# A change to a kernel

A Trainium2 kernel in raw Bass. Each change is traced through the code before it is run; then its result is given, and at the end why.

## The inputs

From the reference program:

~~~python
D_MODEL = 1024
BATCH = 1
SEQ = 2048
DEPTH = 1
DEC_BATCH = 8
DEC_SEQ = 16
PAST_LEN = 4096
CHUNK = 64
POOL_WINDOWS = (2, 4, 8, 16)
POOL_PAST = max(POOL_WINDOWS) - 1
POOL_WIDTH = D_MODEL // 4
POOL_GROUP = POOL_WIDTH // len(POOL_WINDOWS)
CONV_WIDTH = 3 * D_MODEL // 8
CONV_K = 31
SCONV_WIDTH = D_MODEL - POOL_WIDTH - CONV_WIDTH
SCONV_K = 3
MIX_WIDTH = POOL_WIDTH + CONV_WIDTH + SCONV_WIDTH
IN_WIDTH = POOL_WIDTH + 2 * CONV_WIDTH + 3 * SCONV_WIDTH
D_FF = -(-8 * D_MODEL // (3 * 256)) * 256
EPS = 1e-6
kernel_name = 'hybrid_pool_conv_streaming_step'
_drawn_inputs = setup_inputs
def setup_inputs(seed: int = 0) -> dict:
    key = jax.random.key(seed)
    ks = jax.random.split(key, 25)
    f32 = jnp.float32
    def nrm(k, shape, s):
        return jax.random.normal(k, shape, f32) * s
    D = D_MODEL
    return {
        'x_prompt': nrm(ks[0], (BATCH, SEQ, D), 1.0),
        'x_sample': nrm(ks[1], (DEC_BATCH, DEC_SEQ, D), 1.0),
        'c_prompt': nrm(ks[2], (BATCH, D), 1.0),
        'c_sample': nrm(ks[3], (DEC_BATCH, D), 1.0),
        'state_pool': nrm(ks[4], (DEPTH, DEC_BATCH, POOL_PAST, POOL_WIDTH), 1.0),
        'state_conv': nrm(ks[5], (DEPTH, DEC_BATCH, CONV_K - 1, CONV_WIDTH), 0.5),
        'state_sconv': nrm(ks[6], (DEPTH, DEC_BATCH, SCONV_K - 1, SCONV_WIDTH), 1.0),
        'w_ada': nrm(ks[7], (DEPTH, D, 6 * D), 0.5 * D ** -0.5),
        'b_ada': nrm(ks[8], (DEPTH, 6 * D), 0.02),
        'g_pre_mix': 1.0 + nrm(ks[9], (DEPTH, D), 0.05),
        'g_post_mix': 1.0 + nrm(ks[10], (DEPTH, D), 0.05),
        'g_pre_ffn': 1.0 + nrm(ks[11], (DEPTH, D), 0.05),
        'g_post_ffn': 1.0 + nrm(ks[12], (DEPTH, D), 0.05),
        'w_in': nrm(ks[13], (DEPTH, D, IN_WIDTH), D ** -0.5),
        'w_pool': nrm(ks[14], (DEPTH, len(POOL_WINDOWS), POOL_GROUP, POOL_GROUP), POOL_GROUP ** -0.5),
        's_pool': 1.0 + nrm(ks[15], (DEPTH, POOL_WIDTH), 0.05),
        'w_dw': nrm(ks[16], (DEPTH, CONV_K, CONV_WIDTH), CONV_K ** -0.5),
        'b_dw': nrm(ks[17], (DEPTH, CONV_WIDTH), 0.02),
        'ln_g': 1.0 + nrm(ks[18], (DEPTH, CONV_WIDTH), 0.05),
        'ln_b': nrm(ks[19], (DEPTH, CONV_WIDTH), 0.02),
        'w_sc': nrm(ks[20], (DEPTH, SCONV_K, SCONV_WIDTH), SCONV_K ** -0.5),
        'w_out': nrm(ks[21], (DEPTH, MIX_WIDTH, D), MIX_WIDTH ** -0.5),
        'w_gate': nrm(ks[22], (DEPTH, D, D_FF), D ** -0.5),
        'w_up': nrm(ks[23], (DEPTH, D, D_FF), D ** -0.5),
        'w_down': nrm(ks[24], (DEPTH, D_FF, D), D_FF ** -0.5),
    }
def setup_inputs(seed=0):
    import zlib
    import numpy as np
    out = dict(_drawn_inputs(seed))
    spreads = {}
    factors = {'g_post_mix': 3.474,
     'g_pre_ffn': 2.9,
     'g_post_ffn': 4.042,
     's_pool': 7.748,
     'b_dw': 8.0,
     'ln_g': 7.315,
     'ln_b': 37.401}
    for name, (base, spread) in spreads.items():
        noise = np.random.default_rng([zlib.crc32(name.encode()), seed]).standard_normal(out[name].shape)
        drawn = base * np.exp(spread * noise) if base else spread * noise
        out[name] = __import__('jax').numpy.asarray(drawn.astype(out[name].dtype))
    for name, factor in factors.items():
        out[name] = (out[name] * factor).astype(out[name].dtype)
    return out
~~~

## The kernel

This version passes the check below. Parts that the changes do not touch are left out, as marked.

~~~python
from contextlib import ExitStack
import concourse.bass as bass
from concourse import mybir
F32 = mybir.dt.float32
F32R = mybir.dt.float32r
BF16 = mybir.dt.bfloat16
ALU = mybir.AluOpType
ACT = mybir.ActivationFunctionType
P = 128
D = 1024
KD = D // P
T_SAMPLE, T_PROMPT = 128, 2048
SEQS, STEPS = 8, 16
TILES = (T_SAMPLE + T_PROMPT) // P
TB = 3
# ... lines 16 to 19 left out
N = TB * P
RUNS = NT[0] * P // STEPS
EPS = 1e-6
ALIGN, OPERAND = 64, 1024
ROWS = 1 + SEQS
C_PAD, STRIPS = 32, 4
BIAS = C_PAD * (STRIPS - 1) + ROWS
MOD_K = BIAS + 1
WINDOWS = (2, 4, 8, 16)
PAST = max(WINDOWS) - 1
NPOOL, NCONV, NSC = 2, 3, 3
TAPS, STAPS = 31, 3
HIST, SHIST = TAPS - 1, STAPS - 1
# ... lines 33 to 35 left out
NF = FF // P
ORDER = [("a", 0), ("g", 0), ("a", 1), ("g", 1), ("a", 2), ("g", 2), ("h", 0), ("c", 0), ("b", 0),
         ("h", 1), ("c", 1), ("b", 1), ("h", 2), ("c", 2), ("b", 2), ("x", 0), ("x", 1)]
NIN = len(ORDER)
# ... lines 40 to 43 left out
HIGH = {("h", 0): ("c", 0), ("h", 1): ("c", 1), ("h", 2): ("c", 2),
        ("a", 0): ("b", 1), ("a", 1): ("b", 2), ("a", 2): ("b", 0)}
NY1 = NPOOL + NSC
# ... lines 47 to 59 stand in the diff
        STREAM += [("in", c_ + 1, j_) for j_ in range(0 if c_ else EARLY, NIN)]
    if c_:
        STREAM += [("dn", c_ - 1, k_) for k_ in range(NF)]
    STREAM += [("gu", c_, m_, i_) for m_ in range(NF) for i_ in range(2)]
STREAM += [("dn", NB - 1, k_) for k_ in range(NF)]
TOTAL = len(STREAM)
UNIT = {key: n for n, key in enumerate(STREAM)}
SPLITS = []
for key_ in STREAM:
    SPLITS.append((SPLITS[-1] if SPLITS else 0) + (key_[0] != "ada"))
NORMS = [("M", 0), ("M", 1), ("F", 0)]
RES = [("mix", 0)]
for c_ in range(1, NB):
    if c_ + 1 < NB:
        NORMS.append(("M", c_ + 1))
    NORMS.append(("F", c_))
    RES += [("mix", c_), ("ffn", c_ - 1)]
# ... lines 77 to 88 stand in the diff
E_FOLD = E_CNT + NPOOL * PAST
E_END = E_FOLD + ROWS + 1
Q_G1, Q_G2, Q_SP, Q_WDW, Q_BDW, Q_LG, Q_LB, Q_WSC = 0, 8, 16, 18, 18 + 93, 114, 117, 120
# ... lines 92 to 94 left out
        self.sem, self.n = sem, 0
# ... lines 96 to 116 left out
def evac_count(b, j):
    return NIN * b + j + 1
def ff_count(b, m):
    return NF * b + m + 1
def stage(b, i):
    return 4 * b + i + 1
def build(nc, x_all, c_all, consts, consts_a, cols, gpost, b_ada, w_ada, w_mix, w_pool, w_gu, w_dn,
          st_pool, st_conv, st_sconv, y_all, o_pool_p, o_conv_p, o_sconv_p,
          o_pool_s, o_conv_s, o_sconv_s, x1_all):
    ctx = ExitStack()
    with ctx:
        def sb(name, shape, dt=F32, scope=ctx, align=ALIGN):
            return scope.enter_context(nc.sbuf_tensor(name, shape, dt, align_bytes=align))
# ... lines 130 to 135 stand in the diff
            raw = sb("raw", [P, RING, D], scope=under, align=OPERAND)
        wlo = sb("wlo", [P, RING, D], F32R, align=OPERAND)
        with ExitStack() as under:
            pr = sb("pr", [P, 15, N], scope=under, align=OPERAND)
        y_pr = sb("y_pr", [P, 15, N], F32R, align=OPERAND)
        with ExitStack() as under:
            wsum = sb("wsum", [P, 2, WSUM], scope=under, align=OPERAND)
        y_ws = sb("y_ws", [P, 2, WSUM], F32R, align=OPERAND)
        con = sb("con", [P, C_END])
        con_a = sb("con_a", [P, E_END])
        col = sb("col", [P, Q_END])
        shsc = sb("shsc", [P, 4, KD, ROWS])
        gate1 = sb("gate1", [P, D])
        gate2 = sb("gate2", [P, D])
# ... lines 150 to 163 left out
        with ExitStack() as under:
            mod = sb("mod", [MOD_K, 3, D], scope=under)
            xa_s = sb("xa_s", [P, NPOOL, SEQS, PAST + STEPS], scope=under)
            u_s = sb("u_s", [P, NCONV, RUNS, HIST + STEPS], scope=under)
            su_s = sb("su_s", [P, NSC, RUNS, SHIST + STEPS], scope=under)
# ... lines 169 to 173 left out
        g_hi = sb("g_hi", [P, G_RING, N], F32R, align=OPERAND)
        g_lo = sb("g_lo", [P, G_RING, N], F32R, align=OPERAND)
        ps = ctx.enter_context(nc.psum_tensor("ps", [P, 8, 512], F32))
        ident = con[:, C_ID:C_ID + P]
        eps = con[:, C_EPS:C_EPS + 1]
        ones = con_a[:, E_ONES:E_ONES + P]
        c_landed = sem("c_landed")
        const_landed = sem("const_landed")
        gpost_landed = sem("gpost_landed")
# ... lines 183 to 188 stand in the diff
        stored = sem("stored")
        states_stored = sem("states_stored")
        pad_zeroed = sem("pad_zeroed")
# ... lines 192 to 194 left out
        ada_read = sem("ada_read")
        cols_full = sem("cols_full")
        mod_ready = sem("mod_ready")
        gates_full = sem("gates_full")
        gates_made = sem("gates_made")
        w_hi = sem("w_hi")
        w_lo = sem("w_lo")
        w_used = sem("w_used")
# ... lines 203 to 210 left out
        evac_done = sem("evac_done")
# ... lines 212 to 214 left out
        stage_full = sem("stage_full")
        stage_read = sem("stage_read")
# ... lines 217 to 236 left out
        pool_step = sem("pool_step")
        x_v = x_all.rearrange("(n p) d -> p n d", p=P)
        x1_v = x1_all.rearrange("(n p) d -> p n d", p=P)
# ... lines 240 to 245 stand in the diff
            return pr[:, SLOT[kind] + j, :]
        def y_low(i):
            kind, j = Y[i]
# ... lines 249 to 256 left out
        def bank_pair(bank):
            return ps[:, bank:bank + 2, :].rearrange("p a n -> p (a n)")
# ... lines 259 to 262 left out
        def _(sp):
            def source(n):
                key = STREAM[n]
                if key[0] == "ada":
                    return w_ada[key[1]]
                if key[0] == "in":
                    return w_mix[key[2]]
                if key[0] == "out":
                    return w_mix[NIN + key[2]]
                if key[0] == "gu":
                    return w_gu[2 * key[2] + key[3]]
                return w_dn[key[2]]
            def load(*key):
# ... lines 276 to 281 stand in the diff
                    sp.dma_start(xt[:, t, :], x_v[:, T0[b] + t, :]).then_inc(x_landed, 16)
            def load_res(src, b):
                for t in range(NT[b]):
                    sp.dma_start(xr[:, t, :], src[:, T0[b] + t, :]).then_inc(res_landed, 16)
            def store(dst, kind, b):
                sp.wait_ge(res_tiles, res_all(RES.index((kind, b))))
                sp.dma_start(dst[:, T0[b]:T0[b] + NT[b], :], xr[:, 0:NT[b], :]).then_inc(stored, 16)
# ... lines 289 to 330 stand in the diff
                sp.wait_ge(pooled_ready, NPOOL * (b + 1))
                sp.wait_ge(yc_ready, NSC * (b + 1))
                n = NT[b] * P
                for src, dst in (((xa[:, :, n:n + PAST], o_pool_p), (u[:, :, n:n + HIST], o_conv_p),
                                  (su[:, :, n:n + SHIST], o_sconv_p)) if last else
                                 ((xa_s[:, :, :, :], o_pool_s), (u_s[:, :, 0:SEQS, :], o_conv_s),
                                  (su_s[:, :, 0:SEQS, :], o_sconv_s))):
                    sp.dma_start(dst, src).then_inc(states_stored, 16)
            for c in range(NB):
                for k in range(NMIX):
                    load("out", c, k)
                if c + 1 < NB:
                    for j in range(0 if c else EARLY, NIN):
# ... lines 344 to 348 left out
                        if j == 15 and c:
                            wait_stored("mix", c)
                            sp.wait_ge(xn_ready, norm("F", c) + 1)
                            load_res(x1_v, c - 1)
                if c:
                    for k in range(NF):
# ... lines 355 to 357 left out
                        if c == NB - 1 and k == 14:
                            wait_stored("mix", c)
                            sp.wait_ge(xn_ready, norm("F", c) + 1)
                            load_res(x1_v, c - 1)
                for m in range(NF):
                    for i in range(2):
                        load("gu", c, m, i)
                    if m == 4 and c + 2 < NB:
                        sp.wait_ge(t_full, KD * (norm("F", c) + 1))
                        if c:
                            sp.wait_ge(res_tiles, res_all(RES.index(("ffn", c - 1))))
# ... lines 369 to 371 left out
                    if m == 9:
                        if c:
                            wait_stored("ffn", c - 1)
                        else:
                            wait_stored("mix", 0)
                            sp.wait_ge(xn_ready, norm("F", 0) + 1)
# ... lines 378 to 383 left out
            for t in tile_order(r):
                sp.wait_ge(res_tiles, res_tile(r, t))
                sp.dma_start(y_v[:, T0[NB - 1] + t, :], xr[:, t, :]).then_inc(stored, 16)
            sp.wait_ge(states_stored, 16 * 6)
            sp.wait_ge(stored, 16 * (len(RES) - 1 + NT[NB - 1]))
        @block.tensor
        def _(pe):
            def mm(out, lhsT, rhs, start, stop):
                return nc.tensor.matmul(out, lhsT, rhs, start=start, stop=stop, skip_group_check=True)
            def wait_split(n):
# ... lines 394 to 417 stand in the diff
                        o = (i * KD + k) * (ROWS + 1)
# ... lines 419 to 428 stand in the diff
                    pe.wait_ge(xn_ready, q + 1)
                if k >= 2:
                    pe.wait_ge(t_read, KD * q + k - 1)
                for t in range(NT[NORMS[q][1]]):
                    last = nc.tensor.transpose(ps[:, k % 2, t * P:(t + 1) * P], xt[:, t, k * P:(k + 1) * P], ident)
                last.then_inc(t_full, 1)
            def by_columns(n, out, q, w, wait_h):
                s = n % RING
                w_h, w_l = chan(whi[:, s, :]), chan(wlo[:, s, :])
                for k in range(KD):
# ... lines 439 to 442 left out
                    last = mm(out, w_l[:, k, :], h_hi[:, k, 0:w], False, k == KD - 1)
                last.then_inc(w_used, 1)
            def project(b, j):
                n, q, w = UNIT["in", b, j], norm("M", b), NT[b] * P
                if j >= 2:
                    pe.wait_ge(evac_done, evac_count(b, j - 2))
                elif b == 1:
                    pe.wait_ge(t_read, KD * (q + 1))
                else:
                    pe.wait_ge(t_read, KD * q + KD - 1 + j)
                wait_split(n)
                by_columns(n, ps[:, j % 2, 0:w], q, w, j == 0)
            def by_rows(r, tiles, units, before=None):
                for t in tiles:
                    for n, high, low, first, end, parts, count in units:
                        s, c, bank = n % RING, slice(t * P, (t + 1) * P), sum_bank(r, t)
                        if first and before is not None:
                            before(t)
                        if t == tiles[0]:
                            pe.wait_ge(parts, count)
                            wait_split(n)
                        for st, mv, one, two in ((high, whi, first, False), (high, wlo, False, False),
                                                 (low, whi, False, end)):
                            for h in range(2):
                                w = slice(512 * h, 512 * h + 512)
                                last = mm(ps[:, bank + h, :], st[:, c], mv[:, s, w], one, two)
                        if t == tiles[-1]:
                            last.then_inc(w_used, 1)
                        elif end and r == len(RES) - 1:
# ... lines 472 to 482 stand in the diff
                    elif c == NB - 1 and t == 0:
                        pe.wait_ge(silu_ready, ff_count(c - 1, NF - 2))
                        pe.wait_ge(g_ready, ff_count(c - 1, NF - 2))
                by_rows(r, range(NT[c]), [(n, y_high(k), y_low(k), k == 0, k == NMIX - 1, y_lo_ready, NMIX * c + k + 1)],
                        before)
            def down(b, ks):
                r, units = RES.index(("ffn", b)), []
                for k in ks:
                    at = NF * b + k
                    units.append((UNIT["dn", b, k], g_hi[:, at % G_RING, :], g_lo[:, at % G_RING, :], k == 0, k == NF - 1,
# ... lines 493 to 500 left out
            def gate_up(b, m):
                q, w = norm("F", b), NT[b] * P
                for i in range(2):
# ... lines 504 to 508 left out
                    elif i == 0:
                        pe.wait_ge(mix_read, res_tile(RES.index(("ffn", b - 1)), NT[b - 1] - 1) if b else res_all(0))
                    wait_split(n)
                    by_columns(n, ps[:, gu_bank(m, i), 0:w], q, w, m == 0 and i == 0)
            def statistics(b, i):
                w = NT[b] * P
                out = ps[:, 2 + i, 0:w]
                if i < NPOOL:
# ... lines 517 to 523 stand in the diff
                    pe.wait_ge(z_summed, b)
                    last = mm(out, ones, pslot("g", 2)[:, 0:w], True, True)
                elif b:
                    pe.wait_ge(zsq_summed, b)
                    last = mm(out, ones, pslot("b", 0)[:, 0:w], True, True)
                elif i == 2:
                    pe.wait_ge(z_ready, NCONV * (b + 1))
                    for j in range(NCONV):
                        last = mm(out, ones, pslot("a", j)[:, 0:w], j == 0, j == NCONV - 1)
                else:
                    pe.wait_ge(zsq_ready, NCONV * (b + 1))
                    for j in range(NCONV):
# ... lines 536 to 583 stand in the diff
                    if 0 < c < NB - 1:
                        for ch in CHUNKS_AFTER.get(k, []):
                            if ch == 0:
                                pe.wait_ge(silu_ready, ff_count(c - 1, NF - 2))
                                pe.wait_ge(g_ready, ff_count(c - 1, NF - 2))
                            transposes(norm("M", c + 1), ch)
# ... lines 590 to 595 stand in the diff
                        transposes(norm("F", 0), ch)
                else:
                    for k in range(NF):
                        if c < NB - 1 or k >= G_RING:
                            down(c - 1, [k])
                        elif k == 0:
                            down(c - 1, range(G_RING))
                        ch = (k - 6) // 2
                        if k >= 6 and k % 2 == 0 and ch < KD:
                            if ch == 0 and c + 1 < NB:
                                pe.wait_ge(evac_done, evac_count(c + 1, NIN - 1))
# ... lines 607 to 619 left out
        def _(act):
            own = Steps(act_step)
            def high(n):
                s = n % RING
                act.wait_ge(w_landed[s], landed(n))
                nc.scalar.activation(whi[:, s, :], raw[:, s, :], ACT.Copy).then_inc(w_hi, 1)
            def ahead(*key):
                n = UNIT[key] + LEAD
                if n < TOTAL and STREAM[n][0] != "ada":
                    high(n)
            def x_square(q, t):
                kind, b = NORMS[q]
                if kind == "M":
                    if t == 0:
                        act.wait_ge(x_landed, 16 * (loads_before_norm(q) + NT[b]))
                    src = xt[:, t, :]
                else:
                    act.wait_ge(res_tiles, res_tile(RES.index(("mix", b)), t))
                    src = xr[:, t, :]
# ... lines 639 to 643 left out
            def x_normalise(q, t):
# ... lines 645 to 649 left out
                src = xt if kind == "M" else xr
# ... lines 651 to 653 left out
            def mix_squares(kind, b):
                r = RES.index((kind, b))
                for i, t in enumerate(tile_order(r)):
                    if r == len(RES) - 1 and i < NT[b] - 1:
                        act.wait_ge(tile_done, i + 1)
                    else:
                        act.wait_ge(w_used, UNIT[("out", b, NMIX - 1) if kind == "mix" else ("dn", b, NF - 1)] + 1)
# ... lines 661 to 664 left out
            def modulate(q, k):
                kind, b = NORMS[q]
                ph, w, c0 = int(kind == "F"), NT[b] * P, P if b == 0 else 0
                if k == 0:
                    act.wait_ge(mod_ready, 2 + 2 * ph)
                act.wait_ge(t_full, KD * q + k + 1)
                if KD * q + k >= 2:
                    act.wait_ge(h_lo_ready, KD * q + k - 1)
                if b == 0:
                    act.wait_ge(sample_mod, KD * ph + k + 1)
                nc.scalar.activation(h_f[:, k % 2, c0:w], ps[:, k % 2, c0:w], ACT.Identity,
                                     scale=shsc[:, 2 * ph + 1, k, 0:1], bias=shsc[:, 2 * ph, k, 0:1])\
                    .then_inc(t_read, 1)
            def h_split(q, k):
                w = NT[NORMS[q][1]] * P
                act.wait_ge(t_read, KD * q + k + 1)
                nc.scalar.activation(h_hi[:, k, 0:w], h_f[:, k % 2, 0:w], ACT.Copy).then_inc(h_hi_ready, 1)
            def evacuate(b, j):
                kind, c = ORDER[j]
                w = NT[b] * P
                act.wait_ge(w_used, UNIT["in", b, j] + 1)
                src = ps[:, j % 2, 0:w]
                if kind != "x":
                    dst = early[:, j, :] if b == 1 and j < EARLY else pslot(kind, c)[:, 0:w]
                    i = nc.scalar.activation(dst, src, ACT.Sigmoid if kind == "g" else ACT.Copy)
                elif b == 0:
                    act.wait_ge(state_landed, 48)
                    own.step(nc.scalar.activation(
                        xa_s[:, c, :, PAST:], src[:, 0:P].rearrange("p (s t) -> p s t", s=SEQS), ACT.Copy))
                    i = nc.scalar.activation(xa[:, c, PAST:PAST + w - P], src[:, P:], ACT.Copy)
                else:
                    i = nc.scalar.activation(xa[:, c, PAST:PAST + w], src, ACT.Copy)
                i.then_inc(evac_done, 1)
            def pooled_out(b, c):
                w = NT[b] * P
                act.wait_ge(stage_full, stage(b, c))
                nc.scalar.activation(pslot("g", c)[:, 0:w], ps[:, 2 + c, 0:w], ACT.Copy,
                                     scale=col[:, Q_SP + c:Q_SP + c + 1]).then_inc(stage_read, 1)
            def mean_out(b):
                w = NT[b] * P
                act.wait_ge(stage_full, stage(b, 2))
                nc.scalar.activation(pslot("g", 2)[:, 0:w], ps[:, 4, 0:w], ACT.Copy, scale=1.0 / (NCONV * P))\
                    .then_inc(stage_read, 1)
# ... lines 708 to 712 left out
            def var_out(b):
                w = NT[b] * P
                act.wait_ge(stage_full, stage(b, 3))
                r, v = pslot("b", 0)[:, 0:w], pslot("g", 2)[:, 0:w]
                nc.scalar.activation(v, ps[:, 5, 0:w], ACT.Identity, scale=1.0 / (NCONV * P), bias=eps)\
                    .then_inc(stage_read, 1)
                act.wait_ge(stage_read, stage(b, 3))
# ... lines 720 to 722 left out
            def y_split(b, i):
                kind, c = Y[i]
                w = NT[b] * P
                if kind == "g":
                    act.wait_ge(stage_read, stage(b, c))
# ... lines 728 to 732 left out
                nc.scalar.activation(y_high(i)[:, 0:w], pslot(kind, c)[:, 0:w], ACT.Copy).then_inc(y_hi_ready, 1)
# ... lines 734 to 742 left out
            def hidden_high(b, k):
                at = NF * b + k
                act.wait_ge(g_ready, at + 1)
                if at >= G_RING:
                    b0, k0 = divmod(at - G_RING, NF)
                    act.wait_ge(w_used, UNIT["dn", b0, k0] + 1)
                w = NT[b] * P
                nc.scalar.activation(g_hi[:, at % G_RING, 0:w], g_f[:, k, 0:w], ACT.Copy).then_inc(g_hi_ready, 1)
            act.wait_ge(c_landed, 16)
# ... lines 752 to 761 stand in the diff
            for t in range(NT[0]):
# ... lines 763 to 813 stand in the diff
                    if 0 < c < NB - 1:
                        for ch in CHUNKS_AFTER.get(k, []):
                            modulate(norm("M", c + 1), ch)
                            h_split(norm("M", c + 1), ch)
                    elif c and k >= NMIX - G_RING:
                        hidden_high(c - 1, k - (NMIX - G_RING))
                if c + 1 < NB:
                    j0 = 0 if c else EARLY
                    for j in range(j0, NIN):
# ... lines 823 to 855 left out
                for m in range(NF):
# ... lines 857 to 860 left out
                    act.wait_ge(w_used, UNIT["gu", c, m, 0] + 1)
# ... lines 862 to 895 left out
        def _(pool):
            steps = Steps(pool_step)
            def rstd(ssq, out, t0, t1, done):
                w, n = slice(t0, t1), t1 - t0
                at = steps.step(nc.gpsimd.tensor_tensor(ssq[:, w], ssq[:, w], con[:, C_EPS:C_EPS + n], ALU.add))
# ... lines 901 to 941 left out
        def _(dve):
# ... lines 943 to 950 left out
            def low(n):
                s = n % RING
                dve.wait_ge(w_hi, SPLITS[n])
                tt(wlo[:, s, :], raw[:, s, :], whi[:, s, :].bitcast(F32), ALU.subtract).then_inc(w_lo, 1)
            def ahead(*key):
                n = UNIT[key] + LEAD
                if n < TOTAL and STREAM[n][0] != "ada":
                    low(n)
            def columns(i, bank):
                dve.wait_ge(cols_full, i + 1)
                src = ps[:, bank, 0:2 * KD * (ROWS + 1)].rearrange("p (n m) -> p n m", m=ROWS + 1)
                dst = shsc[:, 2 * i:2 * i + 2, :, :].rearrange("p i k r -> p (i k) r")
                after(own.step(nc.vector.tensor_copy(dst, src[:, :, 0:ROWS])))
                tt(dst, dst, src[:, :, ROWS:ROWS + 1].to_broadcast([P, 2 * KD, ROWS]), ALU.add).then_inc(mod_ready, 1)
                g0 = (Q_G1, Q_G2)[i]
                dve.wait_ge(mod_ready, (1, 3)[i])
                stt(shsc[:, 2 * i + 1, :, :], shsc[:, 2 * i + 1, :, :], 1.0,
                    col[:, g0:g0 + KD].unsqueeze(2).to_broadcast([P, KD, ROWS]), ALU.add, ALU.mult)\
                    .then_inc(mod_ready, 1)
            def gate(i, bank):
                dve.wait_ge(gates_full, i + 1)
                src = ps[:, bank:bank + 2, :].rearrange("p a n -> p (a n)")
                dst, by = ((gate1_first, gate1), (gate1, gate1), (gate2_first, gate2), (gate2, gate2))[i]
                tt(dst[:, :], src, by[:, :], ALU.mult).then_inc(gates_made, 1)
# ... lines 975 to 987 left out
            def h_rest(q, k):
                w = NT[NORMS[q][1]] * P
                dve.wait_ge(h_hi_ready, KD * q + k + 1)
                tt(h_lo[:, k, 0:w], h_f[:, k % 2, 0:w], h_hi[:, k, 0:w].bitcast(F32), ALU.subtract)\
                    .then_inc(h_lo_ready, 1)
# ... lines 993 to 1185 left out
            def advance(mixer, count):
                for _ in range(count):
                    next(mixer, None)
# ... lines 1189 to 1196 left out
            def sum_z(b):
                dve.wait_ge(z_ready, NCONV * (b + 1))
                dve.wait_ge(evac_done, evac_count(b, NIN - 1))
# ... lines 1200 to 1203 left out
            def centre(b):
                w = NT[b] * P
                dve.wait_ge(stage_read, stage(b, 2))
# ... lines 1207 to 1224 left out
                    z = pslot("a", j)[:, 0:w]
                    tt(z, z, r, ALU.mult).then_inc(zn_ready, 1)
            for zero in (xa[:, :, 0:PAST], u_s[:, :, SEQS, 0:HIST], u_s[:, :, SEQS + 1, 0:HIST - STEPS],
# ... lines 1228 to 1283 stand in the diff
                    if c == 0:
                        advance(mixer, IN_OUT)
                    if 0 < c < NB - 1:
                        for ch in CHUNKS_AFTER.get(k, []):
                            h_rest(norm("M", c + 1), ch)
                    elif c and k >= NMIX - G_RING:
                        hidden_low(c - 1, k - (NMIX - G_RING))
                if c:
                    mixer = mixing(c + 1) if c + 1 < NB else None
                if c + 1 < NB:
                    j0 = 0 if c else EARLY
                    for j in range(j0, NIN):
# ... lines 1296 to 1301 stand in the diff
                        if c and j >= NIN - 2:
                            hidden_low(c - 1, j - (NIN - 2))
                if c == 0:
                    modulate_samples(norm("F", 0), 0)
                    for ch in range(KD):
                        if ch + 1 < KD:
                            modulate_samples(norm("F", 0), ch + 1)
                        h_rest(norm("F", 0), ch)
# ... lines 1310 to 1321 left out
                for m in range(NF):
# ... lines 1323 to 1346 left out
                    dve.wait_ge(w_used, UNIT["gu", c, m, 1] + 1)
                    tt(g_f[:, m, 0:w], ps[:, gu_bank(m, 1), 0:w], s_buf[:, m % 2, 0:w], ALU.mult).then_inc(g_ready, 1)
# ... lines 1349 to 1356 left out
def kernel(x_prompt, x_sample, c_prompt, c_sample, state_pool, state_conv, state_sconv,
# ... lines 1358 to 1391 left out
    gpost = np.concatenate([np.asarray(g_post_mix), np.asarray(g_post_ffn)])
# ... lines 1393 to 1405 left out
    ins = dict(x_all=x_all, c_all=c_all, consts=consts, consts_a=consts_a, cols=cols, gpost=gpost,
               b_ada=np.asarray(b_ada).reshape(1, 6, D), w_ada=wa, w_mix=w_mix, w_pool=np.asarray(w_pool)[0], w_gu=w_gu, w_dn=w_dn,
               st_pool=state_cols(np.asarray(state_pool)[0]), st_conv=state_cols(np.asarray(state_conv)[0]),
               st_sconv=state_cols(np.asarray(state_sconv)[0]))
# ... lines 1410 to 1414 left out
    aps = [nc.dram_tensor(f"in_{k}", v.shape, F32, kind="ExternalInput").ap() for k, v in ins.items()]
    aps += [nc.dram_tensor(f"out_{k}", s, F32, kind="ExternalOutput").ap() for k, s in outs.items()]
    aps.append(nc.dram_tensor("x1_all", (TILES * P, D), F32, kind="Internal").ap())
# ... lines 1418 to 1426 left out
~~~

## The check

Each version is built for the chip and then run in the instruction-level simulator with its race detector on. The run must end, and the outputs must be finite and agree with the reference within bounds. A version can fail by a data race, a semaphore race, a deadlock, NaN or inf, wrong values, a read of memory that it has not written, or a refusal by the build. The simulator fills memory that was never written with NaN and refuses most reads of bytes that still belong to an earlier tile.

## Change 1, to the kernel above

~~~diff
--- before.py
+++ after.py
@@ -47,13 +47,26 @@
 RING = 6
 G_RING = 3
 LEAD = 4
-ADA_SHIFT, ADA_HEAD, ADA_ALL = 2 * KD, 3 * KD, 6 * KD
 EARLY = 6
-STREAM = [("ada", n) for n in range(ADA_HEAD)]
+PRE = 2 * KD
+PART_READ = {part: n for n, part in enumerate((0, 1, 3, 4, 2, 5))}
+PART_ROW = (0, 1, 2, 0, 1, 0)
+FOUR_IN = {5: 6, 8: 7, 11: 8, 14: 9}
+FOUR_BETWEEN = (4, 5)
+FOUR_EARLY = {1: 10, 3: 11}
+def four(q):
+    return range(STRIPS * q, STRIPS * q + STRIPS)
+STREAM = []
 for j_ in range(NIN):
     STREAM.append(("in", 0, j_))
-STREAM += [("ada", n) for n in range(ADA_HEAD, ADA_ALL)]
-STREAM += [("in", 1, j_) for j_ in range(EARLY)]
+    if j_ in FOUR_IN:
+        STREAM += [("ada", n) for n in four(FOUR_IN[j_])]
+for q_ in FOUR_BETWEEN:
+    STREAM += [("ada", n) for n in four(q_)]
+for j_ in range(EARLY):
+    STREAM.append(("in", 1, j_))
+    if j_ in FOUR_EARLY:
+        STREAM += [("ada", n) for n in four(FOUR_EARLY[j_])]
 for c_ in range(NB):
     STREAM += [("out", c_, k_) for k_ in range(NMIX)]
     if c_ + 1 < NB:
@@ -77,12 +90,12 @@
 RES.append(("ffn", NB - 1))
 CHUNKS_AFTER = {0: [0, 1], 1: [2], 2: [3], 3: [4], 4: [5], 5: [6], 6: [7]}
 STATS_AT = [14, 8, 8, 8, 8]
-IN_FIRST, IN_ADA, IN_OUT = 4, 4, 2
+IN_FIRST, IN_FOUR, IN_BETWEEN, IN_EARLY, IN_OUT = 4, 2, 3, 6, 2
 IN_PROJ = [None, (6, 4), (5, 3), (5, 3), (5, 3), (5, 3)]
 IN_DOWN = 3
 IN_GATE_UP = [5, 5, 5, 5, 5]
 HEAD = 8
-ADA_PAIR = (0, 1, 0, 1, 2, 0)
+ADA_PAIR = (0, 1, 0, 0, 1, 1)
 C_ID, C_EPS, C_NHALF = 0, P, P + TB
 C_END = C_NHALF + TB
 E_ONES, E_SELP, E_SELS, E_CNT = 0, P, 2 * P, 3 * P
@@ -130,6 +143,8 @@
         def sem(name):
             return ctx.enter_context(nc.semaphore(name))
         whi = sb("whi", [P, RING, D], F32R, align=OPERAND)
+        with ExitStack() as under:
+            h_pre = sb("h_pre", [P, 2 * TB, D], scope=under, align=OPERAND)
         h_hi = sb("h_hi", [P, KD, N], F32R, align=OPERAND)
         h_lo = sb("h_lo", [P, KD, N], F32R, align=OPERAND)
         with ExitStack() as under:
@@ -183,6 +198,8 @@
         bias_landed = [sem(f"bias_landed{i}") for i in range(3)]
         state_landed = sem("state_landed")
         w_pool_landed = sem("w_pool_landed")
+        pre_landed = [sem(f"pre_landed{i}") for i in range(PRE)]
+        pre_used = sem("pre_used")
         w_landed = [sem(f"w_landed{i}") for i in range(RING)]
         x_landed = sem("x_landed")
         res_landed = sem("res_landed")
@@ -240,6 +257,14 @@
         y_v = y_all.rearrange("(n p) d -> p n d", p=P)
         def landed(n):
             return 16 * (n // RING + 1)
+        def pre(i):
+            if i < RING:
+                return raw[:, i, :]
+            i -= RING
+            if i < 2 * TB:
+                return h_pre[:, i, :]
+            i -= 2 * TB
+            return pr[:, :, :].rearrange("p s n -> p (s n)")[:, i * D:(i + 1) * D]
         def chan(ap):
             return ap.rearrange("p (k m) -> p k m", k=KD)
         def pslot(kind, j):
@@ -276,6 +301,8 @@
                 n = UNIT[key]
                 if n >= RING:
                     sp.wait_ge(w_used, n - RING + 1)
+                else:
+                    sp.wait_ge(pre_used, n + 1)
                 sp.dma_start(raw[:, n % RING, :], source(n)).then_inc(w_landed[n % RING], 16)
             def load_x(b):
                 for t in range(NT[b]):
@@ -289,42 +316,51 @@
             def wait_stored(kind, b):
                 sp.wait_ge(stored, 16 * (RES.index((kind, b)) + 1))
             sp.dma_start(c_sb[:, :, :], c_all).then_inc(c_landed, 16)
-            for n in range(RING):
-                load("ada", n)
+            for i in range(STRIPS):
+                sp.dma_start(pre(i), w_ada[i]).then_inc(pre_landed[i], 16)
             load_x(0)
             sp.dma_start(con[:, :], consts).then_inc(const_landed, 16)
             sp.dma_start(col[:, :], cols).then_inc(const_landed, 16)
             sp.dma_start(mod[BIAS:MOD_K, :, :], b_ada[:, 0:3]).then_inc(bias_landed[0], 16)
             sp.dma_start(con_a[:, :], consts_a).then_inc(const_landed, 16)
-            for n in range(RING, ADA_HEAD):
-                load("ada", n)
-            sp.dma_start(u_s[:, :, 0:SEQS, :], st_conv).then_inc(state_landed, 16)
-            sp.dma_start(su_s[:, :, 0:SEQS, :], st_sconv).then_inc(state_landed, 16)
-            sp.dma_start(xa_s[:, :, :, :], st_pool).then_inc(state_landed, 16)
+            for i in range(STRIPS, PRE):
+                sp.dma_start(pre(i), w_ada[i]).then_inc(pre_landed[i], 16)
             for j in range(NIN):
                 load("in", 0, j)
-                if j == 2:
+                if j == 3:
+                    sp.dma_start(u_s[:, :, 0:SEQS, :], st_conv).then_inc(state_landed, 16)
+                    sp.dma_start(su_s[:, :, 0:SEQS, :], st_sconv).then_inc(state_landed, 16)
+                    sp.dma_start(xa_s[:, :, :, :], st_pool).then_inc(state_landed, 16)
+                if j == RING - 1:
                     sp.wait_ge(t_full, KD)
                     load_x(1)
-                if j == 4:
+                if j == 8:
                     sp.wait_ge(cols_full, 1)
                     sp.dma_start(mod[BIAS:MOD_K, 0:2, :], b_ada[:, 3:5]).then_inc(bias_landed[1], 16)
-                    for i, dst in enumerate((gate1, gate2)):
-                        sp.dma_start(dst[:, :], gpost[i:i + 1, :].to_broadcast([P, D])).then_inc(gpost_landed, 16)
-                if j == 6:
+                if j == 11:
                     sp.wait_ge(w_pool_zeroed, 1)
                     for g in range(len(WINDOWS)):
                         h = 64 * (g % 2)
                         sp.dma_start(w_pl[h:h + 64, g // 2, h:h + 64], w_pool[g]).then_inc(w_pool_landed, 16)
-                if j == 10:
-                    load_res(x_v, 0)
-            for n in range(ADA_HEAD, ADA_ALL):
-                load("ada", n)
-                if n == 5 * KD:
-                    sp.wait_ge(gates_full, 2)
-                    sp.dma_start(mod[BIAS:MOD_K, 2:3, :], b_ada[:, 5:6]).then_inc(bias_landed[2], 16)
+                if j == 14:
+                    for i, dst in enumerate((gate1, gate2)):
+                        sp.dma_start(dst[:, :], gpost[i:i + 1, :].to_broadcast([P, D])).then_inc(gpost_landed, 16)
+                if j in FOUR_IN:
+                    for n in four(FOUR_IN[j]):
+                        load("ada", n)
+            for q in FOUR_BETWEEN:
+                for n in four(q):
+                    load("ada", n)
             for j in range(EARLY):
                 load("in", 1, j)
+                if j == 1:
+                    sp.wait_ge(cols_full, 2)
+                    sp.dma_start(mod[BIAS:MOD_K, 0:1, :], b_ada[:, 5:6]).then_inc(bias_landed[2], 16)
+                if j in FOUR_EARLY:
+                    for n in four(FOUR_EARLY[j]):
+                        load("ada", n)
+                if j == EARLY - 1:
+                    load_res(x_v, 0)
             def store_states(last):
                 b = NB - 1 if last else 0
                 sp.wait_ge(z_ready, NCONV * (b + 1))
@@ -394,24 +430,23 @@
                 pe.wait_ge(w_lo, SPLITS[n])
             def ada_units(q):
                 g, k0 = STRIPS * q // KD, STRIPS * q % KD
-                if k0 == 0 and g in (2, 3):
-                    pe.wait_ge(ada_read, g - 1)
-                elif k0 == 0 and g == 4:
-                    pe.wait_ge(mod_ready, 2)
-                    pe.wait_ge(gates_made, 1)
-                elif k0 == 0 and g == 5:
-                    pe.wait_ge(ada_read, 3)
-                    pe.wait_ge(gates_made, 2)
+                if k0 == 0 and g > 1:
+                    pe.wait_ge(ada_read, PART_READ[g] - 1)
                 for h in range(2):
                     for i in range(STRIPS):
-                        n, strip = UNIT["ada", STRIPS * q + i], C_PAD * i
+                        at, strip = STRIPS * q + i, C_PAD * i
+                        if at < PRE:
+                            src, there, count, used = pre(at), pre_landed[at], 16, pre_used
+                        else:
+                            n = UNIT["ada", at]
+                            src, there, count, used = raw[:, n % RING, :], w_landed[n % RING], landed(n), w_used
                         if h == 0:
-                            pe.wait_ge(w_landed[n % RING], landed(n))
+                            pe.wait_ge(there, count)
                         last = nc.tensor.matmul(ps[strip:strip + C_PAD, 2 + 2 * ADA_PAIR[g] + h, :], c_s[:, k0 + i, :],
-                                                raw[:, n % RING, 512 * h:512 * h + 512], start=k0 == 0,
+                                                src[:, 512 * h:512 * h + 512], start=k0 == 0,
                                                 stop=k0 + STRIPS == KD, tile_position=(0, strip), skip_group_check=True)
                         if h:
-                            last.then_inc(w_used, 1)
+                            last.then_inc(used, 1)
             def ada_columns(bank):
                 for i in range(2):
                     for k in range(KD):
@@ -419,10 +454,15 @@
                         last = mm(ps[:, bank, o:o + ROWS + 1], mod[:, i, k * P:(k + 1) * P],
                                   con_a[0:MOD_K, E_FOLD:E_FOLD + ROWS + 1], True, True)
                 last.then_inc(cols_full, 1)
-            def gate_rows(i, bank):
-                e = E_SELP if i % 2 else E_SELS
+            def gate_rows(i):
+                e, row = E_SELP if i % 2 else E_SELS, PART_ROW[5 if i >= 2 else 2]
+                pe.wait_ge(ada_read, PART_READ[5 if i >= 2 else 2] + 1)
+                if i:
+                    pe.wait_ge(gates_made, i)
+                else:
+                    pe.wait_ge(mod_ready, 4)
                 for h in range(2):
-                    last = mm(ps[:, bank + h, :], con_a[0:MOD_K, e:e + P], mod[:, 2, 512 * h:512 * h + 512], True, True)
+                    last = mm(ps[:, 6 + h, :], con_a[0:MOD_K, e:e + P], mod[:, row, 512 * h:512 * h + 512], True, True)
                 last.then_inc(gates_full, 1)
             def transposes(q, k):
                 if k == 0:
@@ -472,11 +512,11 @@
                             last.then_inc(tile_done, 1)
             def mix_out(c, k):
                 n, r = UNIT["out", c, k], RES.index(("mix", c))
-                if k == 0 and c == 0:
-                    pe.wait_ge(gates_made, 4)
                 def before(t):
                     if r and t < NT[RES[r - 1][1]]:
                         pe.wait_ge(mix_read, res_tile(r - 1, t))
+                    if c == 0:
+                        pe.wait_ge(*((stage_read, stage(0, 1 + 2 * t)) if t < 2 else (gates_made, 2)))
                     if c and t == TB - 1:
                         pe.wait_ge(silu_ready, ff_count(c - 1, NF - 1))
                         pe.wait_ge(g_ready, ff_count(c - 1, NF - 1))
@@ -517,7 +557,6 @@
                     if b == 0 and i == 0:
                         pe.wait_ge(w_pool_landed, 16 * len(WINDOWS))
                         pe.wait_ge(ada_read, 6)
-                        pe.wait_ge(mod_ready, 4)
                     pe.wait_ge(pooled_ready, NPOOL * b + i + 1)
                     last = mm(out, w_pl[:, i, :], pslot("g", i)[:, 0:w], True, True)
                 elif b and i == 2:
@@ -536,48 +575,47 @@
                         last = mm(out, ones, pslot("b", j)[:, 0:w], j == 0, j == NCONV - 1)
                 last.then_inc(stage_full, 1)
             pe.wait_ge(c_ready, 1)
-            for q in range(ADA_SHIFT // STRIPS):
+            for q in range(3):
                 ada_units(q)
             pe.wait_ge(const_landed, 48)
             transposes(0, 0)
             transposes(0, 1)
-            ada_units(4)
+            ada_units(3)
             pe.wait_ge(bias_landed[0], 16)
             pe.wait_ge(ada_read, 2)
             ada_columns(6)
             for k in range(2, KD):
                 transposes(0, k)
-            ada_units(5)
             for j in range(NIN):
                 project(0, j)
-            pe.wait_ge(ada_read, 3)
-            gate_rows(0, 6)
-            for q in range(ADA_HEAD // STRIPS, ADA_ALL // STRIPS):
-                ada_units(q)
-                if q == 6:
-                    pe.wait_ge(evac_done, evac_count(0, NIN - 1))
-                if q < 10:
-                    transposes(1, 2 * (q - 6))
-                    transposes(1, 2 * (q - 6) + 1)
-                if q == 7:
-                    gate_rows(1, 2)
-                if q == 10:
-                    pe.wait_ge(bias_landed[1], 16)
-                    pe.wait_ge(ada_read, 5)
-                    ada_columns(4)
+                if j in FOUR_IN:
+                    ada_units(FOUR_IN[j])
+            pe.wait_ge(evac_done, evac_count(0, NIN - 1))
+            transposes(1, 0)
+            transposes(1, 1)
+            ada_units(FOUR_BETWEEN[0])
+            for k in range(2, 5):
+                transposes(1, k)
+            pe.wait_ge(bias_landed[1], 16)
+            pe.wait_ge(ada_read, 4)
+            ada_columns(7)
+            for k in range(5, KD - 1):
+                transposes(1, k)
+            ada_units(FOUR_BETWEEN[1])
+            transposes(1, KD - 1)
+            project(1, 0)
+            project(1, 1)
+            ada_units(FOUR_EARLY[1])
+            project(1, 2)
+            project(1, 3)
+            ada_units(FOUR_EARLY[3])
             for i in range(3):
                 statistics(0, i)
-            project(1, 0)
-            project(1, 1)
+            project(1, 4)
+            gate_rows(0)
             statistics(0, 3)
-            project(1, 2)
-            pe.wait_ge(bias_landed[2], 16)
-            gate_rows(2, 6)
-            project(1, 3)
-            pe.wait_ge(gates_made, 3)
-            gate_rows(3, 6)
-            project(1, 4)
             project(1, 5)
+            gate_rows(1)
             for c in range(NB):
                 for k in range(NMIX):
                     mix_out(c, k)
@@ -590,6 +628,11 @@
                 if c + 1 < NB:
                     for j in range(0 if c else EARLY, NIN):
                         project(c + 1, j)
+                        if c == 0 and j == EARLY + 1:
+                            pe.wait_ge(bias_landed[2], 16)
+                            gate_rows(2)
+                        elif c == 0 and j == EARLY + 5:
+                            gate_rows(3)
                 if c == 0:
                     pe.wait_ge(evac_done, evac_count(1, NIN - 1))
                     for ch in range(KD):
@@ -752,10 +795,13 @@
             act.wait_ge(pad_zeroed, 1)
             nc.scalar.activation(c_s[:, :, 0:ROWS], c_sb[:, :, :], ACT.Silu).then_inc(c_ready, 1)
             def ada_out(g):
-                act.wait_ge(w_used, UNIT["ada", KD * g + KD - 1] + 1)
-                if g >= 3:
-                    act.wait_ge(*((gates_full, 2) if g == 5 else (cols_full, 1)))
-                nc.scalar.activation(mod[0:BIAS, g % 3, :], bank_pair(2 + 2 * ADA_PAIR[g])[0:BIAS, :], ACT.Copy)\
+                if g < 2:
+                    act.wait_ge(pre_used, KD * g + KD)
+                else:
+                    act.wait_ge(w_used, UNIT["ada", KD * g + KD - 1] + 1)
+                if g > 2:
+                    act.wait_ge(cols_full, 2 if g == 5 else 1)
+                nc.scalar.activation(mod[0:BIAS, PART_ROW[g], :], bank_pair(2 + 2 * ADA_PAIR[g])[0:BIAS, :], ACT.Copy)\
                     .then_inc(ada_read, 1)
             for t in range(NT[0]):
                 x_square(0, t)
@@ -763,51 +809,52 @@
                 x_normalise(0, t)
             ada_out(0)
             ada_out(1)
+            for n in range(LEAD):
+                high(n)
             for k in range(KD):
                 modulate(0, k)
                 h_split(0, k)
-                if k == 3:
-                    for i in range(ADA_SHIFT + 5):
-                        ahead("ada", i)
-                elif k == 5:
-                    ahead("ada", ADA_SHIFT + 5)
-            ahead("ada", ADA_HEAD - 2)
-            ahead("ada", ADA_HEAD - 1)
+                if k >= KD - 2:
+                    high(LEAD + k - (KD - 2))
             for j in range(NIN):
-                ahead("in", 0, j)
+                if j >= RING - LEAD:
+                    ahead("in", 0, j)
                 evacuate(0, j)
-                if j == 2:
-                    ada_out(2)
                 if j == 8:
                     for t in range(NT[1]):
                         x_square(1, t)
                 if j == 10:
                     for t in range(NT[1]):
                         x_normalise(1, t)
-            for i in range(ADA_HEAD, ADA_ALL):
-                ahead("ada", i)
-                if i < 5 * KD and i % 2:
-                    modulate(1, (i - ADA_HEAD) // 2)
-                    h_split(1, (i - ADA_HEAD) // 2)
-                if i % KD == KD - 1:
-                    ada_out(i // KD)
+                if j in FOUR_IN:
+                    for n in four(FOUR_IN[j]):
+                        ahead("ada", n)
+                    if FOUR_IN[j] % 2:
+                        ada_out(FOUR_IN[j] // 2)
+            for k in range(KD):
+                ahead("ada", STRIPS * FOUR_BETWEEN[0] + k)
+                modulate(1, k)
+                h_split(1, k)
+            ada_out(FOUR_BETWEEN[1] // 2)
+            for j in range(EARLY - 2):
+                ahead("in", 1, j)
+                evacuate(1, j)
+                if j in FOUR_EARLY:
+                    for n in four(FOUR_EARLY[j]):
+                        ahead("ada", n)
+            ada_out(FOUR_EARLY[3] // 2)
             for c in range(NPOOL):
                 pooled_out(0, c)
             mean_out(0)
             for i in range(NY1):
                 y_split(0, i)
-            ahead("in", 1, 0)
-            evacuate(1, 0)
+            ahead("in", 1, EARLY - 2)
+            evacuate(1, EARLY - 2)
             centred_squares(0)
-            ahead("in", 1, 1)
-            evacuate(1, 1)
             var_out(0)
-            ahead("in", 1, 2)
-            evacuate(1, 2)
+            ahead("in", 1, EARLY - 1)
+            evacuate(1, EARLY - 1)
             conformer_out(0)
-            for j in range(3, EARLY):
-                ahead("in", 1, j)
-                evacuate(1, j)
             for c in range(NB):
                 for k in range(NMIX):
                     ahead("out", c, k)
@@ -1228,56 +1275,54 @@
                          su_s[:, :, SEQS, 0:SHIST]):
                 nc.vector.memset(zero, 0.0).then_inc(hist_zeroed, 1)
             dve.wait_ge(const_landed, 48)
+            for n in range(3):
+                low(n)
             columns(0, 6)
             modulate_samples(0, 0)
             for k in range(KD):
                 if k + 1 < KD:
                     modulate_samples(0, k + 1)
                 h_rest(0, k)
-                if k == 4:
-                    for i in range(ADA_SHIFT + 5):
-                        ahead("ada", i)
-                elif k == 6:
-                    ahead("ada", ADA_SHIFT + 5)
+                if k == 5:
+                    low(3)
+            for n in range(LEAD, RING):
+                low(n)
             dve.wait_ge(hist_zeroed, 4)
             dve.wait_ge(state_landed, 48)
             mixer = mixing(0)
-            ahead("ada", ADA_HEAD - 2)
-            ahead("ada", ADA_HEAD - 1)
             for j in range(NIN):
-                ahead("in", 0, j)
-                if j >= 2:
+                if j >= RING - LEAD:
+                    ahead("in", 0, j)
                     advance(mixer, IN_FIRST)
-            for i in range(ADA_HEAD, 5 * KD + 4):
-                ahead("ada", i)
-                if i == ADA_HEAD:
-                    dve.wait_ge(gpost_landed, 32)
-                    gate(0, 6)
-                elif i == 4 * KD:
-                    gate(1, 2)
-                advance(mixer, IN_ADA)
-                if i < 5 * KD and i % 2:
-                    h_rest(1, (i - ADA_HEAD) // 2)
-            columns(1, 4)
+                if j in FOUR_IN:
+                    for n in four(FOUR_IN[j]):
+                        ahead("ada", n)
+                        advance(mixer, IN_FOUR)
+            for k in range(KD):
+                ahead("ada", STRIPS * FOUR_BETWEEN[0] + k)
+                advance(mixer, IN_BETWEEN)
+                h_rest(1, k)
+                if k == 5:
+                    columns(1, 7)
+            for j in range(EARLY - 2):
+                ahead("in", 1, j)
+                advance(mixer, IN_EARLY)
+                if j in FOUR_EARLY:
+                    for n in four(FOUR_EARLY[j]):
+                        ahead("ada", n)
+                        advance(mixer, IN_FOUR)
             finish(mixer)
-            ahead("ada", ADA_ALL - 4)
-            ahead("ada", ADA_ALL - 3)
             centre(0)
-            ahead("ada", ADA_ALL - 2)
             y_rest(0, 0, NY1)
-            ahead("ada", ADA_ALL - 1)
-            ahead("in", 1, 0)
+            ahead("in", 1, EARLY - 2)
             mixer = mixing(1)
-            advance(mixer, 5)
+            advance(mixer, 3)
+            dve.wait_ge(gpost_landed, 32)
+            gate(0, 6)
             normalise(0)
-            ahead("in", 1, 1)
-            gate(2, 6)
-            ahead("in", 1, 2)
-            ahead("in", 1, 3)
+            ahead("in", 1, EARLY - 1)
+            gate(1, 6)
             y_rest(0, NY1, NMIX)
-            ahead("in", 1, 4)
-            gate(3, 6)
-            ahead("in", 1, 5)
             for c in range(NB):
                 for k in range(NMIX):
                     ahead("out", c, k)
@@ -1296,6 +1341,8 @@
                         ahead("in", c + 1, j)
                         if j == j0 + 1:
                             residual("mix", c)
+                        if c == 0 and j in (j0 + 2, j0 + 6):
+                            gate(2 + (j - j0) // 6, 6)
                         first, count = IN_PROJ[c + 1]
                         if j >= first and j != j0 + 1:
                             advance(mixer, count)
~~~

### Trace

1. The hunks, in the diff's order.
- Constants: `STREAM` starts with the input projections, and ada units 24–47 and 16–23 are interleaved. `PRE` = 16, `PART_READ` and `PART_ROW` are new.
- `IN_*` counts and `ADA_PAIR` change, so parts move over bank pairs 2,3 and 4,5.
- `h_pre` lies under `h_hi`/`h_lo`. New semaphores are `pre_landed[16]` and `pre_used`. `pre(i)` views `raw`, `h_pre` and `pr`.
- SP: loads n < 6 wait on `pre_used`. Bias, state, gpost and residual loads move.
- PE: `ada_units`, `gate_rows`, `mix_out.before` and `statistics` waits change. The prologue is reordered. `gate_rows(2)` and `gate_rows(3)` move into the projections of block 1.
- ACT: `ada_out` waits and rows, prologue order.
- DVE: prologue order. Gates 0 and 1 come before the main loop, and gates 2 and 3 inside it at `j in (j0 + 2, j0 + 6)`.

2. Do the early buffers fit? `h_pre` is 6*1024 = 6144 floats. `h_hi` plus `h_lo` is 2*8*384 = 6144 floats, each 12288 bytes, a multiple of 1024, so the cover is exact. The last four use `pr`: 4096 of 5760 floats. The overlay adds no space.

3. Can anything overwrite them too soon? `h_hi` is first written by `h_split(0, 0)` on ACT, after `ada_out(1)`, which waits `pre_used` ≥ 16. `h_lo` follows `h_hi_ready`. `pr` is first written by `evacuate(0, 0)`, later on ACT. Raw slot n takes `("in", 0, n)` after `pre_used` ≥ n + 1, and PE increments in unit order after the h = 1 matmul of that unit. These reuses are ordered.

4. The stream: in 0–5 are units 0–5, ada 24–27 are 6–9, in 6 is 10. PE issues `project` and `ada_units` in the same order: q = 6, 7, 8, 9 after j = 5, 8, 11, 14, then 4, 5, then 10 and 11 after (1,1) and (1,3). `w_used` counts therefore match. Splits: ACT makes 0–3, 4, 5, then from j = 2 `ahead` adds 4; unit 6 is ada and skipped, unit 10 comes from ada 24. DVE keeps the same order with 0–2, 3, 4–5. The counts agree.

5. Ada banks: g0 on 2,3; g1 on 4,5; g3 on 2,3 waits `ada_read` ≥ 1; g4 on 4,5 waits 2; g2 on 2,3 waits 3; g5 on 4,5 waits 4. ACT calls `ada_out` in the order 0, 1, 3, 4, 2, 5, so each wait covers the previous reader of its pair. Statistics wait `ada_read` ≥ 6 before banks 2–5.

6. Rows of `mod`: g3 and g4 overwrite rows 0 and 1 after `cols_full` ≥ 1. g5 overwrites row 0 after `cols_full` ≥ 2. The bias DMA for rows 0:2 waits `cols_full` 1, and that for part 5 waits 2. Row 2 keeps the bias of part 2 from the first load. Gates 0,1 read row 2 after `ada_read` ≥ 5; gates 2,3 read row 0 after 6 and `bias_landed[2]`.

7. Does the middle of the prologue deadlock? DVE reaches `columns(1, 7)` after `h_rest(1, 5)`. That needs transpose (1,5), which PE issues after `ada_columns(7)`; this needs only `ada_read` 4 and `bias_landed[1]`. ACT's `high` for (1,0) at k = 4 needs a slot freed by ada 18, already used by `ada_units(4)`. No cycle appears. `gate_rows(0)` waits `mod_ready` ≥ 4, given by `columns(1, 7)`, which also protects bank 7.

8. Banks 6,7 in the first mixing sum: `before(t)` at c = 0 waits `stage_read` ≥ 2 for t = 0 (banks 2,3), `stage_read` ≥ 4 for t = 1 (banks 4,5), and `gates_made` ≥ 2 for t = 2. `sum_bank` is left out, yet three tiles of two banks are live at once and banks 0,1 serve the projections and the transposes interleaved with later sums. The three sums therefore fill 2–7, and one tile lies in 6,7. Its first write is ordered after gates 0 and 1.

9. Who frees banks 6,7 before `gate_rows(2)`? PE now runs `mix_out(0, 0..7)`, `project(1, 6)`, `project(1, 7)`, then `pe.wait_ge(bias_landed[2], 16)` and `gate_rows(2)`, which writes `ps[:, 6 + h, :]` with `start=True`. Inside it the waits are `ada_read` ≥ 6 and `gates_made` ≥ 2. Both were reached before the sums of tile 2 even began. None of them is `mix_read`.

10. Could the projections carry the order indirectly? `project(1, 6)` waits `evac_done` for (1,4), `project(1, 7)` for (1,5); both evacuations stand in the prologue. `wait_split` of (1,7): its unit is out(0,6) + 4, so its `high` and `low` are issued at `ahead("out", 0, 6)`. Readers of the sums come later: `mix_squares` waits `w_used` of out(0,7), and DVE calls `residual("mix", c)` at j == 7, after `ahead("in", 1, 7)`. PE's waits up to `gate_rows(2)` thus reach no point beyond those reads. The omitted lines in `by_columns` stand in a function that serves every block, and the `wait_h` argument is False here.

11. Is DVE order a substitute? `gate(2, 6)` follows `residual` on DVE, but that orders only the gate's read, not PE's write into the banks. The first printed PE wait on `mix_read` itself for block 0 is in `gate_up`: `pe.wait_ge(mix_read, ... res_all(0))`, after all the projections. The old code finished all gate rows before `mix_out(0, 0)`, with `gates_made` ≥ 4.

12. The consequence: PE may write banks 6,7 while ACT squares or DVE reads the tile 2 sum. The Trainium skill's PSUM page says that PE writing a bank and quadrant while another engine reads it is a collision, without arbitration. Two projections take some microseconds, so timing may let the read win, but no semaphore orders it. `gate_rows(3)` after j = 11 has `gates_made` ≥ 3, which follows the residual through DVE, so it is closed.

13. Forecast: everything in the new prologue closes. The fault met is the unordered write by `gate_rows(2)` against the readers of mix 0's tile in banks 6,7. It holds on every schedule as a missing order, so the race detector is expected to report it. Wrong values would be only the secondary form.

Verdict before the run: it fails with a data race (chance of passing: 7 in 100).

### Result

The version passed the check. It also gave the right result on a Trainium2 chip.

## Why change 1 passed

A near version failed with a data race:

~~~text
PsumBankConflict: PSUM bank conflict (core 0): PE WRITE(ps) and the earlier Activation READ(ps) both use PSUM bank 5, partitions 0-31, and nothing orders them: the earlier instruction is Activation instruction #111 and engine PE is only synchronized with Activation instructions through #110.
Prior Instruction I-15323 : ACT Activation wait:S[stage_full]>=4 out=[dt.float32@pr_set+1920:[[5760, 128], [1, 256]]] in=[dt.float32@ps_set+2560:[[4096, 128], [1, 256]], dt.float32@con_set+128:[[134, 128], [1, 1]], 0.0026041666666666665, 0] func=ActivationFunctionType.Identity  update:S[stage_read]++1
[cut]
~~~

From that version to this one:

~~~diff
--- before.py
+++ after.py
@@ -516,4 +516,6 @@
                     if r and t < NT[RES[r - 1][1]]:
                         pe.wait_ge(mix_read, res_tile(r - 1, t))
+                    if c == 0:
+                        pe.wait_ge(*((stage_read, stage(0, 1 + 2 * t)) if t < 2 else (gates_made, 2)))
                     if c and t == TB - 1:
                         pe.wait_ge(silu_ready, ff_count(c - 1, NF - 1))
~~~

Block 0 has two tiles: 17 tiles with `TB = 3` leave two for the first of six blocks, and the message shows its width as 256. Its mixing sums therefore take only t = 0 and t = 1.

The easiest place to break is t = 1. `statistics(0, 3)` fills bank 5 and `var_out(0)` reads it. `ahead("in", 1, EARLY - 2)`, which splits `("out", 0, 2)`, stands before `var_out` on ACT. The first weights and the early y parts can thus be ready while bank 5 is still unread.

The removed `pe.wait_ge(gates_made, 4)` covered this before: `gate(2, 6)` and `gate(3, 6)` followed `normalise(0)` on DVE, which likely needs `var_out`'s result. Now only gates 0 and 1 come early, and gate 0 stands before `normalise(0)`.

The added wait gives `stage(0, 1)` = 2 for t = 0 and `stage(0, 3)` = 4 for t = 1, so every read of banks 2 to 5 is complete.

The near version lacks exactly that wait. Its message names an Activation waiting `S[stage_full]>=4` that reads `ps_set+2560`, which is 5*512, bank 5, against a PE write. The deciding rule is the PSUM page's: TensorE writing a bank and quadrant under another engine's read must be ordered. The chip run passed.

The trace in hindsight. Step 8 went wrong: "The three sums therefore fill 2–7, and one tile lies in 6,7." It took `TB` tiles for block 0 without counting them. `TILES` is (128 + 2048)/128 = 17, and `IN_PROJ` has six entries with `STATS_AT` and `IN_GATE_UP` five each, so NB = 6 and 17 - 5*3 = 2.

For c = 0 the `(gates_made, 2)` arm of the wait never runs, and the first mixing sums leave banks 6,7 alone. Steps 9 to 13 fall with it. Step 10 also miscounts: with eight `out` units ahead of `("in", 1, 6)`, the unit of (1,7) is out(0,5) + 4, and out(0,6) + 4 is (1,8). `gate_rows(2)` meets only the earlier gate reads, and its own `gates_made` ≥ 2 closes them.

Step 8 also passed quickly over the two arms that matter and did not connect them with the removed `gates_made` ≥ 4. Steps 2 to 7 agree with the code, and the passing run reports nothing against them. Step 12's collision rule is sound but had no pair to act on.

To carry over. When a broad wait before a PSUM reuse is replaced by waits per tile, count the tiles of that block first, then match each bank it writes to the increment of that bank's last reader.
